# A change to a kernel

A Trainium2 kernel in Tile. Each change is traced through the code before it is run; then its result is given, and at the end why.

## The inputs

From the reference program:

~~~python
D_MODEL = 1024
BATCH = 1
SEQ = 512
DEPTH = 1
EPS = 1e-6
POOL_WINDOWS = (2, 4, 8, 16)
POOL_GROUPS = 4
POOL_WIDTH = D_MODEL // 2
POOL_GROUP_DIM = POOL_WIDTH // POOL_GROUPS
DN_HEADS = 8
DN_HEAD_DIM = 128
DN_WIDTH = DN_HEADS * DN_HEAD_DIM
CONV_WIDTH = 4
CHUNK = 64
PEER_HEADS = 8
N_KEYS = 128
N_EXPERTS = N_KEYS * N_KEYS
PEER_TOPK = 16
PEER_HALF = 128
PEER_QUERY_DIM = 2 * PEER_HALF
PEER_BLOCK = 64
SPLIT_POINTS = (
    POOL_WIDTH,
    POOL_WIDTH + 3 * DN_WIDTH,
    POOL_WIDTH + 4 * DN_WIDTH,
    POOL_WIDTH + 4 * DN_WIDTH + DN_HEADS,
    POOL_WIDTH + 4 * DN_WIDTH + 2 * DN_HEADS,
    POOL_WIDTH + 4 * DN_WIDTH + 2 * DN_HEADS + D_MODEL,
)
IN_COLS = POOL_WIDTH + 4 * DN_WIDTH + 2 * DN_HEADS + 2 * D_MODEL
HEAD_DIM = 64
NSA_HEADS = 8
NSA_KV_HEADS = 2
SWA_HEADS = 8
SWA_KV_HEADS = 2
CMP_BLOCK = 32
CMP_STRIDE = 16
CMP_HIDDEN = 256
SLC_BLOCK = 64
N_SELECT = 16
NSA_WINDOW = 512
SWA_WINDOW = 128
Q_BLOCK = 128
RMS_EPS = 1e-6
NEG = -1e30
def setup_inputs(seed=0):
    out = dict(first_inputs(seed))
    for name, value in second_inputs(seed + 1).items():
        if name != "x":
            out[name + "_2"] = value
    return out
def setup_inputs(seed=0):
    import zlib
    import numpy as np
    out = dict(_drawn_inputs(seed))
    spreads = {}
    factors = {'b_ada_2': 4.03, 'g_post_2': 2.67, 'pe_cmp_k_2': 64.0, 'pe_cmp_v_2': 8.0}
    for name, (base, spread) in spreads.items():
        noise = np.random.default_rng([zlib.crc32(name.encode()), seed]).standard_normal(out[name].shape)
        drawn = base * np.exp(spread * noise) if base else spread * noise
        out[name] = __import__('jax').numpy.asarray(drawn.astype(out[name].dtype))
    for name, factor in factors.items():
        out[name] = (out[name] * factor).astype(out[name].dtype)
    return out
~~~

## The kernel

This version passes the check below. Parts that the changes do not touch are left out, as marked.

~~~python
from contextlib import ExitStack
import numpy as np
import concourse.bass as bass
import concourse.tile as tile
from concourse import mybir
from concourse._compat import with_exitstack
F32 = mybir.dt.float32
F16 = mybir.dt.float16
BF16 = mybir.dt.bfloat16
I32 = mybir.dt.int32
U32 = mybir.dt.uint32
AF = mybir.ActivationFunctionType
ALU = mybir.AluOpType
AX = mybir.AxisListType
PSUM = bass.MemoryType.PSUM
DRAM = bass.MemoryType.DRAM
P = 128
S = 512
D = 1024
KD = 8
NH = 8
# ... lines 22 to 24 left out
PAIRS = [(a, b) for a in range(16) for b in range(16) if (a + 1) * (b + 1) <= 16]
GSC = 16384.0
NPAIR = len(PAIRS)
FIRST = [16, 24, 29, 33, 36, 38, 40, 42, 43, 44, 45, 46, 47, 48, 49, 1000]
PAIR_ROWS = [(0, 1, 16), (1, 1, 8), (2, 1, 5), (3, 1, 4), (4, 1, 3), (5, 3, 2), (8, 8, 1)]
PC = {}
# ... lines 31 to 51 left out
def shape_constants():
    p = np.arange(P)
    c1 = np.zeros((P, NC1), np.float32)
    def put(c, t, name, v):
        o, w = t[name]
        v = np.asarray(v, np.float32)
        c[: v.shape[0], o:o + w] = v.reshape(v.shape[0], w)
# ... lines 59 to 63 left out
    for l in range(7):
        b = 1 << l
        i, j = p[:, None] // b, p[None, :] // b
        lv.append((i % 2 == 1) & (j == i - 1))
# ... lines 68 to 84 left out
    for name, v in (("slope", slopes), ("nslope", -slopes), ("islope", 1 / slopes)):
        put(c2, C2, name, np.broadcast_to(v[None], (P, 8)))
    put(c2, C2, "qs", 0.125 / slopes[np.arange(4)[None] + 4 * (p[:, None] // 64)])
    step = np.append(np.diff([0] + FIRST)[:15], 0)
    c3 = np.concatenate([np.repeat(v, 8) for v in (np.array(FIRST), step, np.arange(16))] + [np.repeat(np.arange(P), 2)])
    return c1, c2, np.broadcast_to(c3[None], (P, c3.size)).astype(np.float16)
# ... lines 91 to 98 stand in the diff
GS, GJ, GT = (0,) * 8 + (1, 1, 1, 1), 200, (0, 0)
K0 = 6.0
URGENT = {"d1": (0, 0), "d": (50, 50), "u": (50, 50)}
TK = (1.5, 1.1, 1.0, 0.8)
@with_exitstack
def tile_model(ctx: ExitStack, tc: tile.TileContext, A, out, dbg=None, stop=None):
# ... lines 105 to 109 left out
    V, G, T = nc.vector, nc.gpsimd, nc.tensor
    side = [V]
    act = nc.scalar.activation
    cp = ctx.enter_context(tc.tile_pool(name="consts", bufs=1))
    res = ctx.enter_context(tc.tile_pool(name="resid", bufs=1))
    xp = ctx.enter_context(tc.tile_pool(name="xparts", bufs=1))
    smp = ctx.enter_context(tc.tile_pool(name="small", bufs=2))
    wp = ctx.enter_context(tc.tile_pool(name="wstream", bufs=1))
    banks = {}
    def psum_pools(stack, **sizes):
        banks.clear()
        for name, bufs in sizes.items():
            banks[name] = stack.enter_context(tc.tile_pool(name="ps" + name, bufs=bufs, space=PSUM))
    ps1 = ExitStack()
    psum_pools(ps1, pm=3, pa=4, pt=1)
    drp = ctx.enter_context(tc.tile_pool(name="dram", bufs=1, space=DRAM))
    phase = ExitStack()
    pools = {}
    def slab(name, shape=(P, 512), dt=F32):
        if pools["s"] is None:
            return pools["x"].tile([P, D], F32, tag="ring", name=name, bufs=RING)[:, :512]
        return pools["s"].tile(list(shape), dt, tag="slab", name=name)
    def ptile(name, shape, dt=F32):
        return pools["p"].tile(list(shape), dt, tag="p", name=name)
    def pm(name="pm", shape=(P, 512)):
        return banks["pm"].tile(list(shape), F32, tag="pm", name=name)
    def pa(name="pa", shape=(P, 512)):
        return banks["pa"].tile(list(shape), F32, tag="pa", name=name)
    hT = res.tile([P, KD, S], F32, name="hT")
    for i in range(4):
        nc.sync.dma_start(hT[:, 2 * i:2 * i + 2, :], A["xT"][:, 2 * i:2 * i + 2, :])
    pc = cp.tile([P, NPC], F32, name="pc")
    nc.scalar.dma_start(pc, A["pc"])
    c1 = cp.tile([P, NC1], F32, name="c1")
    nc.sync.dma_start(c1, A["c1"])
    c3 = cp.tile([P, 5 * P], F16, name="c3")
# ... lines 146 to 165 left out
    def pow2(ss, n, nm):
        sb = ss.bitcast(BF16)
        q = "pt" if "pt" in banks else "pm"
        ps = banks[q].tile([P, 1], F32, tag=q, name="ps_ss")
        for u in range(n):
            T.matmul(ps, ones_b, sb[:, 2 * u + 1:2 * u + 2], start=(u == 0), stop=(u == n - 1))
        mi = smp.tile([P, 1], I32, tag="mi", name="mi", bufs=4)
        V.tensor_scalar(mi, ps.bitcast(I32), 1, 0x7F800000, op0=ALU.logical_shift_right, op1=ALU.bitwise_and)
        sc = smp.tile([P, 2], I32, tag="sc" + nm, name="sc" + nm, bufs=(6 if nm == "w" else 1))
        V.tensor_scalar(sc[:, 0:1], mi, -1.0, float(204 << 23), op0=ALU.mult, op1=ALU.add)
        side[0].tensor_scalar(sc[:, 1:2], mi, 1.0, float(50 << 23), op0=ALU.mult, op1=ALU.add)
        f = sc.bitcast(F32)
        return f[:, 0:1], f[:, 1:2]
    seq, place = [], {}
    def plan(key, src, n, kind, group=None, usplit=False):
        place[key] = len(seq)
        seq.append(dict(key=key, src=src, n=n, kind=kind, group=group or key, usplit=usplit))
    plan("ab", A["w_ab"], 320, "split")
    for u in range(26):
        plan(("in", u), A["w_in"][u], 2048, "split")
        if u >= 14:
            plan(("ada", u - 14), A["w_ada"][u - 14], 2048, "raw")
    for u in range(2):
        plan(("pool_up", u), A["w_pool_up"][u], 2048, "split", group="pool_up")
    for u in range(4):
        plan(("dn_up", u), A["w_dn_up"][u], 2048, "split")
# ... lines 192 to 231 stand in the diff
        plan(("in2", u), A["w_in2"][u], 2048, "split")
    for src in range(2):
        plan(("in2", 2 + src), A["w_in2"][2 + src], 2048, "split")
    for u in range(4, 15):
        plan(("in2", u), A["w_in2"][u], 2048, "split")
    for u in range(2):
        plan(("nsa", u), A["w_o_nsa"][u], 2048, "split")
    for u in range(15, 19):
        plan(("in2", u), A["w_in2"][u], 2048, "split")
    for u in range(2):
        plan(("swa", u), A["w_o_swa"][u], 2048, "split")
    for u in range(4):
        plan(("out", u), A["w_out"][u], 2048, "split")
    members = {}
    for e in seq:
# ... lines 247 to 253 stand in the diff
            e = seq[at["load"]]
            e["raw"] = wp.tile([P, 2048], F32, tag="raw", name="raw", bufs=4)
            nc.sync.dma_start(e["raw"][:, :e["n"]], e["src"])
            at["load"] += 1
        if loads:
            return
        def stat():
            e = seq[at["stat"]]
            at["stat"] += 1
            if e["kind"] == "raw":
                return
            m = members[e["group"]]
            j = m.index(e)
            if j == 0:
                gstat[e["group"]] = smp.tile([P, 4], F32, tag="ss", name="ss", bufs=4)
            junk = wp.tile([P, 2048], BF16, tag="junk", name="junk", bufs=1)
            ss = gstat[e["group"]]
            act(junk[:, :e["n"]], e["raw"][:, :e["n"]], AF.Square, accum_out=ss[:, j:j + 1])
            if j == len(m) - 1:
                s, inv = pow2(ss, len(m), "w")
                for x in m:
                    x["s"], x["inv"] = s, inv
        def split_unit():
            e = seq[at["split"]]
            if e["kind"] != "raw":
                n = e["n"]
# ... lines 280 to 286 stand in the diff
                e["sp"] = sp
            at["split"] += 1
        def ahead(k):
            key = seq[at[k]]["key"]
            name = "d1" if key[0] == "d" and (key[1] < R1 or key[1] // 2 in order[1:2]) else key[0]
            p = URGENT.get(name, (0, 0))[k == "split"]
            return tc.high_priority(p) if p else ExitStack()
        while at["stat"] <= min(i + STAT, len(seq) - 1):
# ... lines 295 to 301 stand in the diff
    def need(key):
        i = place[key]
        advance(i)
        e = seq[i]
        assert e["kind"] == "raw" or "sp" in e, key
        return e
    def raw(key):
        e = need(key)
        return e["raw"][:, :e["n"]]
    def descale(e, isx, k=1.0):
        d = smp.tile([P, 1], F32, tag="dsc", name="dsc", bufs=6)
        side[0].tensor_scalar(d, e["inv"], isx, k, op0=ALU.mult, op1=ALU.mult)
        return d
    def mm3(ps, wh, wl, xh, xl, start, stop):
        T.matmul(ps, wh, xh, start=start, stop=False)
        T.matmul(ps, wh, xl, start=False, stop=False)
        T.matmul(ps, wl, xh, start=False, stop=stop)
    def proj3(ps, e, o, x):
        w = e["sp"].rearrange("p a (c k m) -> p a c k m", c=2, k=KD)
        for k in range(KD):
            mm3(ps, w[:, 0, o, k], w[:, 1, o, k], x[k][0], x[k][1], k == 0, k == KD - 1)
    def norm_add(nm, x, w=None, eng=V):
        n = x.shape[-1]
        sq = slab("sq")[:, :n]
        act(sq, x, AF.Square, scale=1.0 if w is None else w)
        if "acc" in nm:
            eng.tensor_tensor(nm["acc"], nm["acc"], sq, op=ALU.add)
        else:
            nm["acc"] = sq
    def norm_cols(nm):
        nt = nm["acc"].shape[-1] // P
        ps = pa("ps_n", (P, 4))
# ... lines 334 to 336 left out
    def rstd_cols(v):
        r = smp.tile([P, 4], F32, tag="rstd", name="rstd", bufs=6)[:, 0:v.shape[-1]]
        act(r, v, AF.Sqrt, bias=epsc, scale=1.0 / D)
        V.reciprocal(r, r)
        return r
    def cols_bcast(r):
        nt = r.shape[-1]
        ps = pa("ps_nb")
        for i in range(nt):
            T.matmul(ps[:, i * P:i * P + P], r[:, i:i + 1].to_broadcast([P, P]), ident, start=True, stop=True)
        return ps[:, 0:nt * P]
    def weight_bound(wcol, n, nm):
        jk = smp.tile([P, 16], F32, tag="wbj", name="wbj", bufs=1)
        ss = smp.tile([P, 4], F32, tag="wbs", name="wbs", bufs=1)
        V.scalar_tensor_tensor(jk[:, :n], wcol, 1.0, wcol, op0=ALU.mult, op1=ALU.mult, accum_out=ss[:, 0:1])
        return pow2(ss, 1, nm)
    def norm3_scale(wname, nm):
        w = pcol(wname)
        s, inv = weight_bound(w, 8, nm)
        sx = cp.tile([P, 3], F32, name="sx" + nm)
        V.tensor_scalar(sx[:, 0:1], s, 1.0 / 32.0, None, op0=ALU.mult)
        V.tensor_scalar(sx[:, 1:2], inv, 32.0, None, op0=ALU.mult)
        ws = cp.tile([P, 8], F32, name="ws" + nm)
        V.tensor_scalar(ws, w, sx[:, 0:1], None, op0=ALU.mult)
        return ws, sx[:, 1:2], (s, inv)
    def norm3(nm, sl, ws, each=None, pool=False):
        r = cols_bcast(rstd_cols(norm_cols(nm)))
        for k in range(KD):
# ... lines 365 to 384 left out
    pools["s"] = phase.enter_context(tc.tile_pool(name="slab1", bufs=22))
    pools["q"] = phase.enter_context(tc.tile_pool(name="q8", bufs=6))
# ... lines 387 to 391 left out
    ws, isx, _ = norm3_scale("mix_norm_w", "m")
    norm3(nrm, slice(0, S), ws, pool=True)
# ... lines 394 to 396 left out
        ps = pm("ps_in")
# ... lines 398 to 405 left out
    ps = pm("ps_ab")
# ... lines 407 to 420 left out
    def delta_gen(half, q4, k4, v4_):
        h0 = half * 4
        st = None
        yield
        for n in range(NCH):
# ... lines 426 to 429 left out
            cb = lambda t: t[:, n, h0:h0 + 4, None].to_broadcast([P, 4, P])
# ... lines 431 to 435 left out
            for r in range(4):
                g1 = gcol[:, n, h0 + r:h0 + r + 1]
# ... lines 438 to 451 left out
            L = d2
# ... lines 453 to 477 left out
            for l in range(1, 7):
                lm = slab("lm")
                G.tensor_tensor(v4(lm), v4(L), lb(l), op=ALU.mult)
                px = pa("ps_x")
# ... lines 482 to 520 left out
            if n < NCH - 1:
# ... lines 522 to 524 left out
                s2 = slab("st")
# ... lines 526 to 531 left out
                st = s2
# ... lines 533 to 544 left out
        V.scalar_tensor_tensor(ab_[r8], xa_[r8], 0.0, ab_[r8], op0=ALU.max, op1=ALU.add)
# ... lines 546 to 564 left out
        V.tensor_tensor(becol, ecol_g, bcol, op=ALU.mult)
# ... lines 566 to 606 left out
    for _ in range(GJ):
# ... lines 608 to 611 left out
    nc.scalar.dma_start(crow, bass.AP(tensor=A["c"].tensor, offset=A["c"].offset, ap=[[0, P], [1, D]]))
# ... lines 613 to 621 left out
        ps, dsc = in_tile(24 + g)
        steps(1, GT[0])
        t = slab("xa")
        act(t, ps, AF.Copy, scale=dsc)
# ... lines 626 to 631 left out
    def pool_sum(g):
# ... lines 633 to 635 left out
        while sh < win_:
            s2 = slab("psum")
# ... lines 638 to 648 left out
        ps = pa("ps_pool")
        T.matmul(ps, pwt[:, g, :], pds[g], start=True, stop=True)
        o = pds[g]
        act(o, ps, AF.Copy, scale=pcol("pool_scale")[:, g:g + 1])
# ... lines 653 to 656 left out
        act(hi, v, AF.Copy, scale=s)
        V.scalar_tensor_tensor(lo, v, s, hi, op0=ALU.mult, op1=ALU.subtract)
    for h in range(NH):
        ps, dsc = in_tile(28 + h)
# ... lines 661 to 683 left out
        ps = pa("ps_rb")
# ... lines 685 to 689 left out
        G.tensor_tensor(z, z, o, op=ALU.mult)
# ... lines 691 to 694 left out
        ps, dsc = in_tile(36 + j)
# ... lines 696 to 701 left out
        act(t, ps, AF.Sigmoid, scale=dsc)
# ... lines 703 to 747 left out
        V.tensor_scalar(c[:, 1:2], e["inv"], inv, 2.0 ** 16, op0=ALU.mult, op1=ALU.mult)
# ... lines 749 to 751 left out
    for u in range(2):
# ... lines 753 to 756 left out
        for c in range(4):
# ... lines 758 to 760 left out
            dt_ = u * 4 + c
            V.scalar_tensor_tensor(gates[dt_], ps, dsc, gates[dt_], op0=ALU.mult, op1=ALU.mult)
    merged = []
    for u in range(4):
# ... lines 765 to 769 left out
        for c in range(2):
            dt_ = u * 2 + c
# ... lines 772 to 778 left out
            merged.append((t[:, 0], t[:, 1]))
    dump("merged", gates[11])
    ws2, isx2, (s_w, inv_w) = norm3_scale("ffn_norm_w", "f")
    nrm = [{}, {}]
    dscs = {}
    def mix(u, c, sl):
        e = need(("mix", u))
        if u not in dscs:
            dscs[u] = descale(e, rg[:, 1:2])
        o = xs[u * 2 + c][:, sl]
        ps = pm("ps_mo")[:, :sl.stop - sl.start]
        proj3(ps, e, c, [(a[:, sl], b[:, sl]) for a, b in merged])
        V.scalar_tensor_tensor(o, ps, dscs[u], o, op0=ALU.mult, op1=ALU.add)
        for i, h in enumerate((HA, HB)):
# ... lines 793 to 797 left out
    for u in range(2):
        for c in range(2):
            mix(u, c, slice(0, S))
# ... lines 801 to 812 left out
    px = phase.enter_context(tc.tile_pool(name="px", bufs=1))
    pools["x"] = px
    side[0] = G
    stage1 = ExitStack()
    s1 = stage1.enter_context(tc.tile_pool(name="stage1", bufs=1))
    pools["s"] = stage1.enter_context(tc.tile_pool(name="slab2", bufs=14))
    keys = raw("keys").rearrange("p (j m) -> p j m", j=16)
    xrow = px.tile([P, D], F32, tag="row", name="xrow")
    for i in range(2):
        act(xrow[:, i * 512:i * 512 + 512], xps[i], AF.Copy, scale=isx2)
    xnd = [(a[:, P:], b[:, P:]) for a, b in xn]
    vi = s1.tile([P, 2048], F32, name="vi")
    val = vi[:, 0:1024].rearrange("p (t f h k) -> p t f h k", t=4, f=2, h=NH)
    idx = vi.bitcast(U32)[:, 1024:2048].rearrange("p (t f h k) -> p t f h k", t=4, f=2, h=NH)
    def top16(items):
        for v, w, bv, bi in items:
            V.max(bv[:, 0:8], v)
        for v, w, bv, bi in items:
            V.max_index(bi[:, 0:8], bv[:, 0:8], v)
        for v, w, bv, bi in items:
            V.match_replace(w, bv[:, 0:8], v, -3.0e38)
        for v, w, bv, bi in items:
            V.max(bv[:, 8:16], w)
        for v, w, bv, bi in items:
            V.max_index(bi[:, 8:16], bv[:, 8:16], w)
    wk = cp.tile([P, 2], F32, name="wk")
    V.tensor_scalar(wk[:, 0:1], s_w, 2.0 ** -37, None, op0=ALU.mult)
    V.tensor_scalar(wk[:, 1:2], inv_w, 2.0 ** 23, None, op0=ALU.mult)
# ... lines 841 to 886 stand in the diff
        if s < P:
            V.scalar_tensor_tensor(r, r, 1.0, xrow, op0=ALU.mult, op1=ALU.mult, accum_out=rowu[:, s:s + 1])
            if s == P - 1:
                act(rowu, rowu, AF.Gelu)
                V.tensor_tensor(rowg, rowg, rowu, op=ALU.mult)
            return
        s -= P
        g = rowg[:, s:s + 1]
        if not ysum:
            y = pools["2"].tile([P, D], F32, tag="ysum", name="ysum", bufs=1)
            V.tensor_scalar(y, r, g, None, op0=ALU.mult)
# ... lines 898 to 912 stand in the diff
    def rows_done():
        tick(1000)
        y = ysum[0]
        for i in range(2):
            ps = pa("ps_yt")
            for j in range(4):
# ... lines 919 to 988 stand in the diff
        nc.scalar.copy(i2T[:, sl], ps[:, 2 * P:3 * P])
        act(ghT[:, sl], ps[:, 0:P], AF.Copy, scale=GSC)
        V.scalar_tensor_tensor(glT[:, sl], ps[:, 0:P], GSC, ghT[:, sl], op0=ALU.mult, op1=ALU.subtract)
    def gate_chunk(ch):
        stg = [s1.tile([P, 64, 32], F32, tag="stg", name="stg", bufs=3) for _ in range(2)]
        for o8 in range(4):
            t0 = ch * 32 + o8 * 8
            B, Ah, Al = (slab(n_, (P, 4, P, 2), F16) for n_ in ("ohB", "ohA", "ohL"))
            im = iota_m[:, None].to_broadcast([P, 4, P, 2])
            col = lambda t: t[:, t0:t0 + 8].rearrange("p (q e) -> p q e", e=2)[:, :, None, :].to_broadcast([P, 4, P, 2])
            V.tensor_tensor(Ah, im, col(i1T), op=ALU.is_equal)
            V.tensor_tensor(B, im, col(i2T), op=ALU.is_equal)
            V.tensor_tensor(Al, Ah, col(glT), op=ALU.mult)
            A2 = slab("ohH", (P, 4, P, 2), F16)
# ... lines 1003 to 1016 left out
    for j in range(16):
        if j % 2 == 0:
            early(QD[j // 2])
        h, f = divmod(j, 2)
        e = need(("q", j // 2))
        if j < 2:
            if j == 0:
                qps = [pm("ps_q"), pm("ps_q")]
                for sl in (HA, HB):
                    for c in range(2):
                        proj3(qps[c][:, sl], e, c, [(a[:, sl], b[:, sl]) for a, b in xn])
            ps = qps[j]
        else:
            ps = pm("ps_q")
            proj3(ps, e, j % 2, xn)
        if "dsc" not in e:
            e["dsc"] = descale(e, isx2)
        qT = slab("pq")
        act(qT, ps, AF.Copy, scale=e["dsc"])
        ps = pa("ps_sc")
        for tt in range(4):
            T.matmul(ps[:, tt * P:(tt + 1) * P], qT[:, tt * P:(tt + 1) * P], keys[:, j, :], start=True, stop=True)
        sc, sc2 = slab("sc"), slab("sc2")
# ... lines 1040 to 1045 stand in the diff
        gelu[g] = t
    def load_gates(g, q=nc.sync):
        gt = pools["2"].tile([P, TD // 32, 4, 32], F32, tag="gt", name="gt", bufs=2)
        hf, o = divmod(g * 4, 64)
# ... lines 1050 to 1058 stand in the diff
            hi, lo = (v.rearrange("p i (c t) -> p c i t", t=32) for v in (ct[:, 0], ct[:, 1].bitcast(BF16)))
            V.scalar_tensor_tensor(t, gt, ca[:, 0:1], t, op0=ALU.mult, op1=ALU.mult)
# ... lines 1061 to 1083 stand in the diff
                norm_add(nm[2], x, pcol("final_norm_w")[:, dt_:dt_ + 1], eng=G)
            elif piece is None:
                tick(TK[1] if 2 * q >= R1 else TK[2])
    for op in PLAN.split():
        if op == "D":
# ... lines 1089 to 1124 stand in the diff
        t = smp.tile([P, 4], F32, tag="r1b", name="r1b", bufs=2)[:, :n // P]
        V.tensor_tensor(t, r1, r1, op=ALU.mult)
        V.tensor_tensor(t, t, pB, op=ALU.mult)
        r2 = rstd_cols(t)
        V.tensor_tensor(r2, r2, r1, op=ALU.mult)
        t = cols_bcast(r2)
        for k in range(KD):
            v = slab("nv")[:, :n]
            V.scalar_tensor_tensor(v, xs[k][:, sl], gss[:, k:k + 1], t, op0=ALU.mult, op1=ALU.mult)
            act(xn[k][0][:, sl], v, AF.Identity, bias=gss[:, 8 + k:9 + k])
            V.scalar_tensor_tensor(xn[k][1][:, sl], v, gss[:, 8 + k:9 + k], xn[k][0][:, sl],
# ... lines 1136 to 1142 stand in the diff
    lp = phase.enter_context(tc.tile_pool(name="late", bufs=1))
    c2 = lp.tile([P, NC2], F32, name="c2")
    nc.scalar.dma_start(c2, A["c2"])
    def k2(name):
        o, w = C2[name]
        return c2[:, o:o + w]
    def p2(ct):
        e = need(("in2", ct // 2))
        if ct < 2:
            ps = p01[ct]
        else:
            ps = pm("ps_in2")
            proj3(ps, e, ct % 2, xn)
        if "dsc" not in e:
            e["dsc"] = descale(e, ish2)
        return ps, e["dsc"]
    def tproj(ct, nm, f=AF.Copy, k=None):
        ps, dsc = p2(ct)
        if k is not None:
            d = smp.tile([P, 1], F32, tag="dq", name="dq", bufs=2)
# ... lines 1163 to 1165 left out
        act(t, ps, f, scale=dsc)
        return t
    wn = [need(("nat", u)) for u in range(2)]
    ndsc = descale(wn[0], ish2)
    vnat, gnsa = [], []
    def first(sl):
        e = need(("in2", 0))
        for c in range(2):
            proj3(p01[c][:, sl], e, c, [(a[:, sl], b[:, sl]) for a, b in xn])
    for tt in range(4):
        ps = pm("ps_nat")
        for k in range(KD):
            w = wn[k // 4]["sp"][:, :, :4 * 408].rearrange("p a (k m) -> p a k m", k=4)[:, :, k % 4, :]
            sl = slice(tt * P, (tt + 1) * P)
# ... lines 1180 to 1182 left out
            T.matmul(ps[:, 0:408], xl, w[:, 0], start=False, stop=(k == KD - 1))
        t = slab("vnat")
        act(t[:, 0:384], ps[:, 0:384], AF.Copy, scale=ndsc)
        act(t[:, 384:408], ps[:, 384:408], AF.Sigmoid, scale=ndsc)
        vnat.append(t)
        if tt == 2:
            p01 = [pa("ps_in2") for _ in range(2)]
            first(slice(0, 384))
    first(slice(384, 512))
    w1s = {}
    for src in range(2):
        for u in range(2):
            for i in range(4):
                t = slab("cmpw")
                nc.sync.dma_start(t, A["w_cmp1"][src, u][:, i * 512:i * 512 + 512])
# ... lines 1198 to 1200 left out
    nc.scalar.dma_start(wc2, A["w_cmp2"])
# ... lines 1202 to 1204 left out
    for src in range(2):
        ps, dsc = p2(src)
        pk = lp.tile([P, 2, S], F32, tag="pack", name="pack", bufs=2)
        for g in range(2):
            gs = slice(g * 64, g * 64 + 64)
# ... lines 1210 to 1218 left out
    psum_pools(ps2, pm=2, pa=3, pp=2, po=1)
# ... lines 1220 to 1252 left out
    def cmp_probs(qt):
        qsl = slice(qt * P, qt * P + P)
        pg = [pa("ps_c"), pa("ps_c")]
        for r in range(4):
            for g in range(2):
                gs = slice(g * 64, g * 64 + 64)
# ... lines 1259 to 1261 left out
        for g in range(2):
            g4 = lambda t: t.rearrange("p (r c) -> p r c", r=4)
            V.tensor_tensor(g4(s_[:, g * 124:g * 124 + 124]), g4(pg[g][:, 0:124]),
                            cmp_dist[:, qt, None, :].to_broadcast([P, 4, 31]), op=ALU.add)
        s3 = s_[:, 0:248].rearrange("p (h c) -> p h c", h=NH)
# ... lines 1267 to 1269 left out
        V.tensor_tensor(s3, s3, bc(mx), op=ALU.subtract)
# ... lines 1271 to 1277 left out
        V.tensor_tensor(s3, s3, bc(l_), op=ALU.mult)
# ... lines 1279 to 1294 left out
    def scores_a(j, qt):
        nk = (qt + 1) * P
# ... lines 1297 to 1320 left out
    def values_a(j, qt, po):
        nk = (qt + 1) * P
        mx, ss = state.pop((j, qt))
        nm = smp.tile([P, 2, 2], F32, tag="nma", name="nma", bufs=2)
        l_ = smp.tile([P, 2, 2], F32, tag="la", name="la", bufs=2)
        V.tensor_tensor(nm, mx, nsl[:, None, HP(j)].to_broadcast([P, 2, 2]), op=ALU.mult)
        for br in range(2):
            for e in range(2):
                act(ss[br, e][:, :nk], ss[br, e][:, :nk], AF.Exp, bias=nm[:, br, e:e + 1],
                    scale=2.0 ** -(j + 4 * e + 1), accum_out=l_[:, br, e:e + 1])
        V.reciprocal(l_, l_)
        gates_ = vnat[qt][:, 392:408].rearrange("p (b h) -> p b h", b=2)[:, :, HP(j)]
        V.tensor_tensor(l_, l_, gates_, op=ALU.mult)
# ... lines 1334 to 1355 left out
    def scores_b(j):
        mx = smp.tile([P, 4, 2], F32, tag="mxb", name="mxb", bufs=2)
        ss = {}
        for q2 in range(2):
            pss = [pa("ps_s"), pa("ps_s")]
            for qt in (q2 * 2, q2 * 2 + 1):
                kt0 = max(qt - 1, 0)
                nk = (qt + 1 - kt0) * P
# ... lines 1364 to 1367 left out
            for e in range(2):
                ss[q2, e] = s_ = slab("s")
                for qt in (q2 * 2, q2 * 2 + 1):
                    nk = P if qt == 0 else 256
                    c = qt % 2 * 256
                    V.tensor_tensor_reduce(out=s_[:, c:c + nk], in0=pss[e][:, c:c + nk], in1=k2("dist_swa")[:, -nk:],
                                           scale=1.0, scalar=-3.0e38, op0=ALU.add, op1=ALU.max,
                                           accum_out=mx[:, qt, e:e + 1])
        state[j, "b"] = (mx, ss)
    def values_b(j, po):
        mx, ss = state.pop((j, "b"))
        b4 = lambda t: t[:, None, HP(j)].to_broadcast([P, 4, 2])
        nm = smp.tile([P, 4, 2], F32, tag="nmb", name="nmb", bufs=2)
        l_ = smp.tile([P, 4, 2], F32, tag="lb", name="lb", bufs=2)
        es = smp.tile([P, 4, 2], F32, tag="esb", name="esb", bufs=2)
        V.tensor_tensor(mx, mx, b4(sinks), op=ALU.max)
        V.tensor_tensor(nm, mx, b4(nsl), op=ALU.mult)
        for qt in range(4):
            for e in range(2):
                nk = P if qt == 0 else 256
# ... lines 1388 to 1392 left out
        V.tensor_tensor(l_, l_, es, op=ALU.add)
        V.reciprocal(l_, l_)
        for q2 in range(2):
# ... lines 1396 to 1398 left out
            for e in range(2):
                for qt in (q2 * 2, q2 * 2 + 1):
                    nk = P if qt == 0 else 256
# ... lines 1402 to 1414 left out
        V.tensor_scalar(d, dsc, 0.5, None, op0=ALU.mult)
# ... lines 1416 to 1418 left out
        ps, dsc = p2(zc + 2 * j + ab)
        d = half(dsc)
        t = slab("zt")
        act(t, ps, AF.Tanh, scale=d)
        V.scalar_tensor_tensor(t, t, 1.0, ps, op0=ALU.add, op1=ALU.mult)
# ... lines 1424 to 1427 left out
        V.scalar_tensor_tensor(t, t, d, po, op0=ALU.mult, op1=ALU.mult)
# ... lines 1429 to 1432 left out
        ps, dsc = p2(21 + i)
        t = slab("mgate")
        act(t, ps, AF.Tanh, scale=half(dsc))
# ... lines 1436 to 1442 left out
    pos = {}
    for i, (j, x) in enumerate(units):
        if i + 1 < len(units):
            scores(units[i + 1])
        if x in (0, "b"):
            pos[j] = po = banks["po"].tile([P, 512], F32, tag="po", name="ps_o")
# ... lines 1449 to 1465 left out
    for i in range(2):
        s_, inv = pow2(o_ss[i], 4, f"o{i}")
# ... lines 1468 to 1479 left out
    for ab, nm in enumerate(("nsa", "swa")):
        for u in range(2):
# ... lines 1482 to 1492 left out
            for c in range(4):
# ... lines 1494 to 1496 left out
                dt_ = u * 4 + c
# ... lines 1498 to 1515 left out
        ps = pm("ps_out")[:, :sl.stop - sl.start]
# ... lines 1517 to 1543 left out
def layout(i):
    f = lambda a: np.asarray(a)
    L = {}
# ... lines 1547 to 1562 left out
    for nm in ("a_log", "dt_bias"):
        o, _ = PC[nm]
# ... lines 1565 to 1571 left out
    xa, qkv, z, be, al, ga, gb = np.split(w, [512, 3584, 4608, 4616, 4624, 5648], axis=1)
    t = _tiles(qkv)
    order = [part * 8 + half * 4 + r for half in range(2) for part in range(3) for r in range(4)]
# ... lines 1575 to 1582 left out
    L["w_query"] = _units(_tiles(f(i["peer_w_query"])[0]), 2)
# ... lines 1584 to 1588 left out
    up = f(i["peer_up"])[0].reshape(64, 2, P, D)
# ... lines 1590 to 1602 left out
    nat = np.concatenate([kvs[:, 128:], kvw[:, 128:], kvb[:, 128:], gn], 1)
# ... lines 1604 to 1626 left out
~~~

## The check

Each version is built for the chip and then run in the instruction-level simulator with its race detector on. The run must end, and the outputs must be finite and agree with the reference within bounds. A version can fail by a data race, a semaphore race, a deadlock, NaN or inf, wrong values, a read of memory that it has not written, or a refusal by the build. The simulator fills memory that was never written with NaN and refuses most reads of bytes that still belong to an earlier tile. Tile gives a tile its slot at its first write; tiles of one tag take their slots in the order in which the code first writes them, while other ready work may be reordered; a deadlock over slots is found when the kernel is built. The race detector takes semaphore waits and drains, with what follows from them, as order. Queue order serves between TensorE's matmuls and transposes, except in the row-tile case below; on another engine it does not order a compute instruction's write after an earlier compute instruction's read, whatever the distance. It also counts as data races, when nothing orders them, two engines on one PSUM bank and 32-partition quadrant, reads included; two matmuls from different row tiles of one tiling mode into one bank and quadrant; and two Pool instructions in which different Q7 cores both read or both write the same 16 partitions, the cores being counted from each operand's start partition. A wait on an engine's compute instruction covers its earlier compute instructions. Most reads of SBUF or PSUM bytes last written under another tensor's name are refused, padding included.

## Change 1, to the kernel above

~~~diff
--- before.py
+++ after.py
@@ -91,8 +91,9 @@
 R1 = 20
 TD = 384
 RING = 4
+SPB = 3
 GB = 3
-PLAN = "s0 D s1 D g0 D g1 D g2 D g3 D s2 D g4 D g5 D g6 D g7 D s3 g8 D g9 g10 D g11"
+PLAN = "D s1 D g0 D g1 D g2 D g3 D s2 D g4 D g5 D g6 D g7 D s3 g8 D g9 g10 D g11"
 QD = (0, 1, 1, 1, 1, 1, 1, 1)
 SL3 = 40
 DEC = 17
@@ -192,40 +193,45 @@
     for u in range(4):
         plan(("mix", u), A["w_mix_out"][u], 2048, "split")
     plan("keys", A["keys"], 2048, "raw")
-    nd = 0
-    for u in range(8):
-        for g in range(nd, nd + QD[u]):
-            for v in range(2):
-                plan(("d", g, v), A["down"][g * 2 + v], 2048, "split", group=("d", g))
-        nd += QD[u]
-        plan(("q", u), A["w_query"][u], 2048, "split")
     order, fresh = [], list(range(R1 // 2, 16))
     for i in range(R1 // 2):
         order.append(i)
         while fresh and len(order) * R1 < (i + 1) * 32:
             order.append(fresh.pop(0))
-    events = [("D", g) for g in range(R1)]
-    prep = lambda q: [("D" if g >= R1 else "L", g) for g in (2 * q, 2 * q + 1)]
-    pre = {i: prep(q) for i, q in enumerate(order)}
-    for i in range(16):
-        if i == 0:
-            events += pre[0] + [("C", order[0])] + [e for e in pre[1] if e[0] == "D"]
-            if pre[1][0][0] == "L":
-                events += pre[1]
+    early_ = lambda q: 2 * q < R1
+    halves_ = lambda q: [("D", g, u) for g in (2 * q, 2 * q + 1) for u in range(2)]
+    slots = [[[] for _ in range(4)] for _ in order]
+    for i, q in enumerate(order):
+        if i > 1 and not early_(q):
+            free = [s for w in slots[i - 2:i - 1] for s in w]
+            for j, x in enumerate(halves_(q)):
+                free[j * len(free) // 4].append(x)
+    stage2 = [("L", order[0])] + ([("L", order[1])] if early_(order[1]) else halves_(order[1])) + [("C", order[0])]
+    for i, q in enumerate(order):
         if i + 1 < 16:
-            events.append(("C", order[i + 1]))
-        if i + 2 < 16 and pre[i + 2][0][0] == "L":
-            events += pre[i + 2]
-        events.append(("U", order[i]))
-        if i + 2 < 16 and pre[i + 2][0][0] == "D":
-            events += pre[i + 2]
-    for e, g in events[nd:]:
-        if e == "D":
-            for u in range(2):
-                plan(("d", g, u), A["down"][g * 2 + u], 2048, "split", group=("d", g))
-        elif e == "U":
-            for u in range(4):
-                plan(("u", g, u), A["up"][g * 4 + u], 2048, "split", usplit=g != order[15] or u < 2)
+            stage2.append(("C", order[i + 1]))
+        if i + 2 < 16 and early_(order[i + 2]):
+            stage2.append(("L", order[i + 2]))
+        for u in range(4):
+            stage2 += [("U", q, u)] + slots[i][u]
+    def plan_down(g, u):
+        plan(("d", g, u), A["down"][g * 2 + u], 2048, "split")
+    nd = 0
+    for u in range(8):
+        for g in range(nd, nd + QD[u]):
+            plan_down(g, 0)
+            plan_down(g, 1)
+        nd += QD[u]
+        plan(("q", u), A["w_query"][u], 2048, "split")
+    for g in range(nd, R1):
+        plan_down(g, 0)
+        plan_down(g, 1)
+    for x in stage2:
+        if x[0] == "D":
+            plan_down(*x[1:])
+        elif x[0] == "U":
+            q, u = x[1:]
+            plan(("u", q, u), A["up"][q * 4 + u], 2048, "split", usplit=q != order[15] or u < 2)
     for u in range(2):
         plan(("nat", u), A["w_nat"][u], 4 * 408, "split", group="nat")
     for u in range(2):
@@ -247,7 +253,7 @@
         members.setdefault(e["group"], []).append(e)
     at = {"load": 0, "stat": 0, "split": 0}
     LOAD, STAT, SPLIT = 3, 3, 1
-    gstat = {}
+    gstat, hold = {}, [place["nat", 0]]
     rq = {"t": -K0, "in": 0, "out": 0}
     def advance(i, loads=False, split=0):
         while at["load"] <= min(i + LOAD, len(seq) - 1):
@@ -280,7 +286,7 @@
                 if e["usplit"]:
                     sp = pools["2"].tile([P, 2, 2048], F16, tag="usp", name="usp", bufs=2)
                 else:
-                    sp = wp.tile([P, 2, 2048], F16, tag="sp", name="sp", bufs=3)
+                    sp = wp.tile([P, 2, 2048], F16, tag="sp", name="sp", bufs=SPB)
                 act(sp[:, 0, :n], e["raw"][:, :n], AF.Copy, scale=e["s"])
                 rq["lo"] = V.scalar_tensor_tensor(sp[:, 1, :n], e["raw"][:, :n], e["s"], sp[:, 0, :n],
                                                   op0=ALU.mult, op1=ALU.subtract)
@@ -295,7 +301,7 @@
             with ahead("stat"):
                 stat()
         while at["split"] <= min(i + (split or SPLIT), len(seq) - 1):
-            if seq[at["split"]]["kind"] != "raw" and "s" not in seq[at["split"]]:
+            if seq[at["split"]]["kind"] != "raw" and "s" not in seq[at["split"]] or at["split"] == hold[0]:
                 break
             with ahead("split"):
                 split_unit()
@@ -841,46 +847,39 @@
     first_, step_, iota_ = (c3[:, i * P:(i + 1) * P].rearrange("p (a h) -> p a h", h=NH) for i in range(3))
     ged = drp.tile([R1, P, 4 * TD], F32, name="gedram")
     rowg = px.tile([P, P], F32, name="rowg")
-    rowi = px.tile([P, P], I32, name="rowi")
+    rowi = [px.tile([P, 64], I32, name="rowi") for _ in range(2)]
     rowu = px.tile([P, P], F32, name="rowu")
     iota_m = c3[:, 3 * P:].rearrange("p (m e) -> p m e", e=2)
     selT = s1.tile([P, 4, TD], F16, name="selT")
     i1T, i2T, ghT, glT = (selT[:, i] for i in range(4))
     gd = drp.tile([TD // 32, 2, P, 64, 32], F32, name="gdram")
-    rows_on = []
+    lim = [0]
     gelu, gts, cexp, csg, yds = {}, {}, {}, {}, {}
-    last = [0]
-    def expert_down(g):
-        if g < R1:
-            t = s1.tile([P, TD // 32, 4, 32], F32, tag="gelu", name="gelu", bufs=2)
-        else:
-            t = pools["2"].tile([P, TD // 32, 4, 32], F32, tag="gelu", name="gelu", bufs=GB)
-        gs = None
-        for i in range(4):
-            e = need(("d", g, i // 2))
-            last[0] = place["d", g, i // 2]
-            if gs is None:
-                gs = descale(e, isx2)
-                cs = smp.tile([P, 2], F32, tag="cs", name="cs", bufs=R1 + 4)
-                G.tensor_scalar(cs[:, 0:1], e["s"], wk[:, 0:1], None, op0=ALU.mult)
-                G.tensor_scalar(cs[:, 1:2], e["inv"], wk[:, 1:2], None, op0=ALU.mult)
-                csg[g] = cs
+    def expert_down(g, u):
+        if u == 0:
+            pool, n = (s1, 2) if g < R1 else (pools["2"], GB)
+            gelu[g] = pool.tile([P, TD // 32, 4, 32], F32, tag="gelu", name="gelu", bufs=n)
+        t, e = gelu[g], need(("d", g, u))
+        gs = descale(e, isx2)
+        if g // 2 not in csg:
+            csg[g // 2] = smp.tile([P, 2, 4], F32, tag="cs", name="cs", bufs=R1 // 2 + 3)
+        cs, j = csg[g // 2], g % 2 * 2 + u
+        G.tensor_scalar(cs[:, 0, j:j + 1], e["s"], wk[:, 0:1], None, op0=ALU.mult)
+        G.tensor_scalar(cs[:, 1, j:j + 1], e["inv"], wk[:, 1:2], None, op0=ALU.mult)
+        for c in range(2):
             ps = pm("ps_d")
-            proj3(ps[:, :TD], e, i % 2, xnd)
-            act(t[:, :, i], ps[:, :TD].rearrange("p (c t) -> p c t", t=32), AF.Gelu, scale=gs)
-            if rows_on:
-                tick(TK[0] if g >= R1 else TK[3], 2 * P if g >= R1 else P - 1)
-        if g < R1:
-            nc.scalar.dma_start(ged[g], t.rearrange("p c i t -> p (c i t)"))
-        else:
-            gelu[g] = t
-    LAG = 3
+            proj3(ps[:, :TD], e, c, xnd)
+            act(t[:, :, 2 * u + c], ps[:, :TD].rearrange("p (c t) -> p c t", t=32), AF.Gelu, scale=gs)
+            tick(TK[0] if g >= R1 else TK[3])
+        if g < R1 and u:
+            nc.scalar.dma_start(ged[g], gelu.pop(g).rearrange("p c i t -> p (c i t)"))
+    LAG = RING - 1
     rows_, ysum = {}, []
     def fetch(s):
         r = px.tile([P, D], F32, tag="ring", name="ring", bufs=RING)
         src = A["down_rows"] if s < P else A["up_rows"]
         G.indirect_dma_start(out=r, out_offset=None, in_=src,
-                             in_offset=bass.IndirectOffsetOnAxis(ap=rowi[:, s % P:s % P + 1], axis=0))
+                             in_offset=bass.IndirectOffsetOnAxis(ap=rowi[s % P // 64][:, s % 64:s % 64 + 1], axis=0))
         rows_[s] = r
     def row_step(s):
         r = rows_.pop(s)
@@ -898,15 +897,16 @@
             ysum.append(y)
         else:
             V.scalar_tensor_tensor(ysum[0], r, g, ysum[0], op0=ALU.mult, op1=ALU.add)
-    def tick(n, most=2 * P):
-        rq["t"] = min(rq["t"] + n, most)
-        while rq["in"] < LAG:
-            fetch(rq["in"])
-            rq["in"] += 1
-        while rq["out"] < min(int(rq["t"]), 2 * P):
-            while rq["in"] <= min(rq["out"] + LAG, 2 * P - 1):
+    def tick(n):
+        if not lim[0]:
+            return
+        rq["t"] = min(rq["t"] + n, lim[0])
+        while rq["out"] < int(rq["t"]) or rq["in"] < LAG:
+            while rq["in"] <= min(rq["out"] + LAG, lim[0] - 1):
                 fetch(rq["in"])
                 rq["in"] += 1
+            if rq["out"] >= int(rq["t"]):
+                break
             with tc.issue_after(rq["ins" if "ins" in rq else "lo"].ins):
                 row_step(rq["out"])
             rq["out"] += 1
@@ -919,70 +919,73 @@
                 T.transpose(ps[:, j * P:(j + 1) * P], y[:, (i * 4 + j) * P:(i * 4 + j + 1) * P], ident)
             o = hT[:, i * 4:i * 4 + 4, 0:P]
             V.tensor_tensor(o, o, ps.rearrange("p (j m) -> p j m", j=4), op=ALU.add)
-    ev = list(events)
+    done = [0]
     def early(n=1):
         for _ in range(n):
-            if ev[0] == ("D", R1 - 1) or ev[0][1] < R1 and ev[0][0] == "D":
-                expert_down(ev.pop(0)[1])
+            expert_down(done[0], 0)
+            expert_down(done[0], 1)
+            done[0] += 1
     def over_a(o, a, b, op):
-        V.tensor_tensor(o, a, b[:, :, None, :].to_broadcast([P, 16, 16, NH]), op=op)
+        V.tensor_tensor(o, a, b[:, :, None, :].to_broadcast([P, 16, 16, b.shape[-1]]), op=op)
     def sum_a(o, t):
         n = 8
         while n:
             d = t[:, 0:n] if n > 1 else o
             V.tensor_tensor(d if n > 1 else o[:, None], t[:, 0:n], t[:, n:2 * n], op=ALU.add)
             n //= 2
-    def select(tt):
-        ih = smp.tile([P, 2, 16, NH], F16, tag="ih", name="ih", bufs=1)
-        V.tensor_copy(ih, idx[:, tt].rearrange("p f h k -> p f k h"))
-        di = smp.tile([P, 16, NH], F16, tag="di", name="di", bufs=1)
+    def select(tt, h0=0, h1=NH):
+        nh, hs = h1 - h0, slice(h0, h1)
+        nk = nh * 16
+        ih = smp.tile([P, 2, 16, nh], F16, tag="ih", name="ih", bufs=1)
+        V.tensor_copy(ih, idx[:, tt, :, hs].rearrange("p f h k -> p f k h"))
+        di = smp.tile([P, 16, nh], F16, tag="di", name="di", bufs=1)
         V.memset(di[:, 15], 0.0)
         V.tensor_tensor(di[:, 0:15], ih[:, 0, 1:16], ih[:, 0, 0:15], op=ALU.subtract)
-        cand = slab("cand")[:, :NH * NPAIR].rearrange("p (h c) -> p h c", h=NH)
+        cand = slab("cand")[:, :nh * NPAIR].rearrange("p (h c) -> p h c", h=nh)
         o = 0
         for a0, na, nb in PAIR_ROWS:
             n = na * nb
-            shp = [P, NH, na, nb]
+            shp = [P, nh, na, nb]
             V.tensor_tensor(cand[:, :, o:o + n].rearrange("p h (a b) -> p h a b", a=na),
-                            val[:, tt, 0, :, a0:a0 + na, None].to_broadcast(shp),
-                            val[:, tt, 1, :, None, 0:nb].to_broadcast(shp), op=ALU.add)
+                            val[:, tt, 0, hs, a0:a0 + na, None].to_broadcast(shp),
+                            val[:, tt, 1, hs, None, 0:nb].to_broadcast(shp), op=ALU.add)
             o += n
         tp = slab("tp")
-        top = tp[:, 0:P].rearrange("p (h k) -> p h k", h=NH)
-        ex = tp[:, P:2 * P].rearrange("p (h k) -> p h k", h=NH)
-        pos = tp.bitcast(U32)[:, 3 * P:4 * P].rearrange("p (h k) -> p h k", h=NH)
-        c2_ = slab("cand2").rearrange("p (h c) -> p h c", h=NH)
-        top16([(cand[:, h, :], c2_[:, h, :NPAIR], top[:, h], pos[:, h]) for h in range(NH)])
-        p16, st, i1, i2 = (smp.tile([P, 16, NH], F16, tag=t, name=t, bufs=1) for t in ("p16", "st", "i1", "i2"))
+        top = tp[:, 0:nk].rearrange("p (h k) -> p h k", h=nh)
+        ex = tp[:, P:P + nk].rearrange("p (h k) -> p h k", h=nh)
+        pos = tp.bitcast(U32)[:, 3 * P:3 * P + nk].rearrange("p (h k) -> p h k", h=nh)
+        c2_ = slab("cand2")[:, :nh * 64].rearrange("p (h c) -> p h c", h=nh)
+        top16([(cand[:, h, :], c2_[:, h, :NPAIR], top[:, h], pos[:, h]) for h in range(nh)])
+        p16, st, i1, i2 = (smp.tile([P, 16, nh], F16, tag=t, name=t, bufs=1) for t in ("p16", "st", "i1", "i2"))
         ge, t1, t2 = (s1.tile([P, 64, 32], F32, tag="stg", name="stg", bufs=3).rearrange("p i t -> p (i t)")
-                      .bitcast(F16)[:, 0:2048].rearrange("p (a k h) -> p a k h", a=16, k=16) for _ in range(3))
-        each = lambda t: t[:, None].to_broadcast([P, 16, 16, NH])
+                      .bitcast(F16)[:, 0:256 * nh].rearrange("p (a k h) -> p a k h", a=16, k=16) for _ in range(3))
+        each = lambda t: t[:, None].to_broadcast([P, 16, 16, nh])
         V.tensor_copy(p16, pos.rearrange("p h k -> p k h"))
-        over_a(ge, each(p16), first_, ALU.is_ge)
-        over_a(t2, ge, step_, ALU.mult)
+        over_a(ge, each(p16), first_[:, :, 0:nh], ALU.is_ge)
+        over_a(t2, ge, step_[:, :, 0:nh], ALU.mult)
         over_a(t1, ge, di, ALU.mult)
         sum_a(st, t2)
         sum_a(i1, t1)
         V.tensor_tensor(st, p16, st, op=ALU.subtract)
-        V.tensor_tensor(i1, i1, ih[:, 0, 0:1].to_broadcast([P, 16, NH]), op=ALU.add)
-        over_a(ge, each(st), iota_, ALU.is_equal)
+        V.tensor_tensor(i1, i1, ih[:, 0, 0:1].to_broadcast([P, 16, nh]), op=ALU.add)
+        over_a(ge, each(st), iota_[:, :, 0:nh], ALU.is_equal)
         over_a(t2, ge, ih[:, 1], ALU.mult)
         sum_a(i2, t2)
-        V.tensor_tensor(ex, top, top[:, :, 0:1].to_broadcast([P, NH, 16]), op=ALU.subtract)
+        V.tensor_tensor(ex, top, top[:, :, 0:1].to_broadcast([P, nh, 16]), op=ALU.subtract)
         act(ex, ex, AF.Exp)
-        sm = smp.tile([P, NH, 1], F32, tag="sm", name="sm", bufs=1)
+        sm = smp.tile([P, nh, 1], F32, tag="sm", name="sm", bufs=1)
         V.tensor_reduce(sm, ex, AX.X, ALU.add)
         V.reciprocal(sm, sm)
-        w = rowg if tt == 0 else tp[:, P:2 * P]
-        V.tensor_tensor(w.rearrange("p (h k) -> p h k", h=NH), ex, sm.to_broadcast([P, NH, 16]), op=ALU.mult)
+        w = rowg[:, h0 * 16:h1 * 16] if tt == 0 else tp[:, P:2 * P]
+        V.tensor_tensor(w.rearrange("p (h k) -> p h k", h=nh), ex, sm.to_broadcast([P, nh, 16]), op=ALU.mult)
         if tt == 0:
             V.tensor_scalar(i1, i1, float(P), None, op0=ALU.mult)
-            V.tensor_tensor(rowi.rearrange("p (h k) -> p k h", h=NH), i1, i2, op=ALU.add)
+            V.tensor_tensor(rowi[h0 // 4].rearrange("p (h k) -> p k h", h=nh), i1, i2, op=ALU.add)
             return
         sl = slice((tt - 1) * P, tt * P)
         ps = pa("ps_tr")
         for i, v in enumerate((i1, i2)):
-            V.tensor_copy(tp[:, (2 + i) * P:(3 + i) * P].rearrange("p (h k) -> p k h", h=NH), v)
+            V.tensor_copy(tp[:, (2 + i) * P:(3 + i) * P].rearrange("p (h k) -> p k h", h=nh), v)
         for i in range(3):
             T.transpose(ps[:, i * P:(i + 1) * P], tp[:, (1 + i) * P:(2 + i) * P], ident)
         nc.scalar.copy(i1T[:, sl], ps[:, P:2 * P])
@@ -1040,6 +1043,9 @@
         nc.scalar.copy(sc, ps)
         top16([(sc[:, tt * P:(tt + 1) * P], sc2[:, tt * P:(tt + 1) * P], val[:, tt, f, h], idx[:, tt, f, h])
                for tt in range(4)])
+        if j % 8 == 7:
+            select(0, j // 8 * 4, j // 8 * 4 + 4)
+            lim[0] = 64 + j // 8 * 64
     def load_gelu(g):
         t = pools["2"].tile([P, TD // 32, 4, 32], F32, tag="gelu", name="gelu", bufs=GB)
         nc.sync.dma_start(t.rearrange("p c i t -> p (c i t)"), ged[g])
@@ -1050,9 +1056,11 @@
         q.dma_start(gt.rearrange("p c i t -> p c (i t)"), gd[:, hf, :, o:o + 4, :].rearrange("c p i t -> p c (i t)"))
         gts[g] = gt
     def combine(*gs):
-        ca, cb = (csg[g] for g in gs)
-        V.tensor_tensor(ca[:, 0:1], ca[:, 0:1], cb[:, 0:1], op=ALU.min)
-        V.tensor_tensor(ca[:, 1:2], ca[:, 1:2], cb[:, 1:2], op=ALU.max)
+        cs = csg[gs[0] // 2]
+        ca = smp.tile([P, 2], F32, tag="ca", name="ca", bufs=3)
+        V.tensor_reduce(ca[:, 0:1], cs[:, 0], AX.X, ALU.min)
+        V.tensor_reduce(ca[:, 1:2], cs[:, 1], AX.X, ALU.max)
+        csg[gs[0] // 2] = ca
         for g in gs:
             t, gt = gelu.pop(g), gts.pop(g)
             ct = pools["2"].tile([P, 2, 4, TD], F16, tag="cexp", name="cexp", bufs=4)
@@ -1061,23 +1069,23 @@
             nc.scalar.copy(hi, t)
             V.tensor_tensor(lo, t, hi, op=ALU.subtract)
             cexp[g] = ct
-    def expert_up(q, piece=None, nm=None):
+    def expert_up(q, u, piece=None, nm=None):
         sl = piece or slice(0, TD)
         n = sl.stop - sl.start
-        for dt_ in range(KD):
-            e = need(("u", q, dt_ // 2))
-            if (q, dt_ // 2) not in yds:
-                yds[q, dt_ // 2] = smp.tile([P, 1], F32, tag="yd", name="yd", bufs=5)
-                G.tensor_tensor(yds[q, dt_ // 2], e["inv"], csg[2 * q][:, 1:2], op=ALU.mult)
+        e = need(("u", q, u))
+        if (q, u) not in yds:
+            yds[q, u] = smp.tile([P, 1], F32, tag="yd", name="yd", bufs=5)
+            G.tensor_tensor(yds[q, u], e["inv"], csg[q][:, 1:2], op=ALU.mult)
+        w8 = e["sp"].rearrange("p a (i m) -> p a i m", i=8)
+        for dt_ in (2 * u, 2 * u + 1):
             ps = pm("ps_u") if piece and dt_ % 2 else pa("ps_u")
-            w8 = e["sp"].rearrange("p a (i m) -> p a i m", i=8)
             for i in range(8):
                 ct = cexp[2 * q + i // 4]
                 w = w8[:, :, i, dt_ % 2 * P:(dt_ % 2 + 1) * P]
                 ch, cl = ct[:, 0, i % 4, sl], ct[:, 1, i % 4, sl].bitcast(BF16)
                 mm3(ps[:, :n], w[:, 0], w[:, 1], ch, cl, i == 0, i == 7)
             o = xs[dt_][:, P + sl.start:P + sl.stop]
-            rq["ins"] = V.scalar_tensor_tensor(o, ps[:, :n], yds[q, dt_ // 2], o, op0=ALU.mult, op1=ALU.add)
+            rq["ins"] = V.scalar_tensor_tensor(o, ps[:, :n], yds[q, u], o, op0=ALU.mult, op1=ALU.add)
             if nm is not None:
                 x = xs[dt_][:, nm[0]]
                 norm_add(nm[1], x)
@@ -1089,36 +1097,35 @@
             early()
         elif op[0] == "s":
             select(int(op[1:]))
-            if op == "s0":
-                rows_on.append(1)
         else:
             gate_chunk(int(op[1:]))
-    while ev[0][0] == "D" and ev[0][1] < R1:
-        early()
+    early(R1 - done[0])
     stage1.close()
     pools["2"] = phase.enter_context(tc.tile_pool(name="stage2", bufs=1))
     pools["s"] = None
     nU, lg = 0, [g for q in order for g in (2 * q, 2 * q + 1)]
     for g in lg[:2]:
         load_gates(g, nc.scalar)
-    for e_, g in ev:
-        if e_ == "D":
-            expert_down(g)
-        elif e_ == "L":
-            load_gelu(g)
-        elif e_ == "C":
-            combine(2 * g, 2 * g + 1)
+    lim[0] = 2 * P
+    for x in stage2:
+        if x[0] == "D":
+            expert_down(*x[1:])
+        elif x[0] == "L":
+            load_gelu(2 * x[1])
+            load_gelu(2 * x[1] + 1)
+        elif x[0] == "C":
+            combine(2 * x[1], 2 * x[1] + 1)
             nU += 2
-            for x in lg[nU:nU + 2]:
-                load_gates(x)
-        elif e_ == "U":
-            if g != order[15]:
-                expert_up(g)
+            for g in lg[nU:nU + 2]:
+                load_gates(g)
+        elif x[1] != order[15]:
+            expert_up(*x[1:])
     rows_done()
     x2s = []
     for sl, pc_ in ((slice(0, 384), slice(0, 256)), (slice(384, 512), slice(256, 384))):
         nm = (sl, {}, {})
-        expert_up(order[15], pc_, nm)
+        for u in range(4):
+            expert_up(order[15], u, pc_, nm)
         n = sl.stop - sl.start
         pA, pB = norm_cols(nm[1]), norm_cols(nm[2])
         r1 = rstd_cols(pA)
@@ -1136,7 +1143,7 @@
                                    op0=ALU.add, op1=ALU.subtract)
         x2s.append((sl, r1))
     phase.close()
-    side[0] = V
+    side[0], hold[0] = V, None
     if stop == "peer":
         return
     pools["s"] = phase.enter_context(tc.tile_pool(name="slab3", bufs=SL3))
~~~

### Trace

1. The diff, in order.
 - Constants: `SPB = 3` and a PLAN without `s0`.
 - Plan: each down half gets its own group, and `stage2` replaces `events`.
 - `hold` stops splitting at `place["nat", 0]`.
 - `sp` takes `bufs=SPB`.
 - `rowi` turns from one [P, 128] tile into two [P, 64] tiles in `px`; `lim` replaces `rows_on`.
 - `expert_down(g, u)` works in halves; tag `cs` is [P, 2, 4] with 13 bufs.
 - `fetch` indexes `rowi[s % P // 64]`; `tick` is capped by `lim[0]`.
 - `select` takes a head range and is called at j = 7 and j = 15.
 - `combine` adds tag `ca`; `expert_up` takes `u`.
 - The stage-2 loop is rewritten, and `hold` is cleared at the end.

2. Plan order against use. `QD` sums to 8, and `for g in range(nd, R1)` adds 8..19, two units each. `early(QD[j // 2])` runs before each query unit at even j, and PLAN contains twelve `D` (8 + 12 = 20). After that `stage2` drives both the plan and the calls. `order` starts 0, then 10 (1*20 < 32), then 1. The two walks agree.

3. Unit statistics. Each `d` half is now its own group, so `pow2(ss, 1, "w")` allocates one `sc` per half. `STAT` runs three ahead, so roughly four or five are live out of 6, the same density as the `u` units. `s` exists two steps before `SPLIT` needs it. `hold[0]` only breaks the split loop at the first `nat` unit; the keys before it are below that index. `need` for any earlier unit is satisfied. It is cleared before `need(("nat", u))`. This closes.

4. `cs` and `ca`. `csg[g // 2]` gets columns j = g % 2 * 2 + u, which runs 0..3, so all four are written before `V.tensor_reduce(ca[:, 0:1], cs[:, 0], AX.X, ALU.min)`. Ten early pairs plus the late pairs fit in 13, because `combine` releases them. `ca` with 3 bufs has at most two live: combine of `order[i + 1]` comes before the ups of `order[i]`. This closes.

5. `gelu` in stage 2, GB = 3. `stage2` begins with L 0 (tiles for g = 0 and 1), then halves of pair 10 (g = 20 and 21), then C 0. Tile g = 21 is the fourth and needs g = 0's slot, whose reader `combine(0, 1)` is later in code. Is this a cycle? `combine(0, 1)` needs `gelu[0]`, `gelu[1]`, two `gt` loads, `csg[0]` and `cexp` slots, none of which depends on g = 21. Other ready work may be reordered, so the copies can be scheduled before the stalled activation. This closes under that rule.

6. `select` at half width. nh = 4, nk = 64. `cand` is 4*NPAIR wide, `cand2` is 256, `top` is 0:64, `ex` is 128:192, `pos` is 384:448. `first_[:, :, 0:nh]` is [P, 16, 4] and broadcasts to [P, 16, 16, 4]. The views `ge`, `t1`, `t2` take 1024 F16 out of 4096. At j = 7, h = 3 and f = 1 are written, so heads 0..3 have both factors. At j = 15, heads 4..7 do. `rowg[:, 0:64]` and then `rowg[:, 64:128]` are filled. Legal and written.

7. `rowi`. The line is `rowi = [px.tile([P, 64], I32, name="rowi") for _ in range(2)]`, and `px` is opened with `bufs=1`. No `tag` and no `bufs` are given. The default tag comes from the name, and tiles of one tag share the pool's bufs, which is 1 here. Both tiles therefore have tag `rowi` and one slot. The code elsewhere fits this reading: `name="sx" + nm` and `name="ws" + nm` are varied per call in the bufs=1 pool `cp`, and lists of several tiles such as `stg` pass `bufs=3`.

8. First writes. `select(0, 0, 4)` writes `rowi[h0 // 4]` = `rowi[0]` at j = 7 and takes the slot. `select(0, 4, 8)` writes `rowi[1]` at j = 15. It can have the slot only once `rowi[0]` is released, after all of its accessors.

9. Who reads `rowi[0]`? `fetch(s)` uses `rowi[s % P // 64]`. For s = 0 the index is 0; for s = 63 it is 0; for s = 64 it is 1; for s = 127 it is 1; for s = 128 it is 0 again (128 % 128 = 0); for s = 191 it is 0; for s = 192 it is 1. So `rowi[0]` has readers up to s = 191, issued once `lim[0] = 2 * P` in stage 2.

10. Could the readers s = 128..191 run before `rowi[1]` is written? Each fetch writes a `ring` tile, tag `ring`, 4 bufs, first written in code order. `fetch(128)` comes after `fetch(64)`, which gathers with offsets from `rowi[1]`. With four slots, row 128's tile needs slots freed by `row_step(124)`, whose fetch itself reads `rowi[1]`. So:
 - `rowi[1]`'s first write waits for release of `rowi[0]`;
 - that release waits for `fetch(191)`;
 - `fetch(191)` waits, through the ring, for fetches 64..127;
 - those wait for `rowi[1]`'s write.
 The circle is closed and holds on every ordering. `row_step(128)` also needs `rowg` times the Gelu of `rowu`, made from rows 0..127, 64..127 among them, which adds a second arc.

11. Does a line break the circle? The old code had a single [P, 128] `rowi`, so there was no second claimant. Nothing in the printed lines gives the second tile its own tag or raises the bufs of `px`. The remaining doubt is whether the builder distinguishes equal names in one pool, which the stated default does not suggest.

12. `tick` under `lim`. At lim = 64, `min(rq["out"] + LAG, 63)` bounds fetches to 63, so `rowi[1]` is not read before j = 15 in code order. `rq["t"]` begins at -6 and `int` of it is negative, so only the first `LAG` fetches are reached. The inner while fetches up to index out + 3, four rows in four ring slots, and the loop breaks. No unwritten read.

13. `ysum` and the Gelu. `s == P - 1` performs the Gelu on `rowu`, all 128 columns written by then. `rows_done` ticks 1000 with lim 256, so all 256 rows finish. No fault apart from the slot.

14. Weighing. Halved selection, per-half statistics and reordered stage 2 hold in the printed lines. The two `rowi` tiles on one slot, with the first still read after the second is needed, form a slot cycle independent of schedule. It is met when the kernel is built, before any value or race could be seen. The forecast is a deadlock over slots.

Verdict before the run: it deadlocks (chance of passing: 12 in 100).

### Result

The version deadlocked.

~~~text
DeadlockException: Deadlock detected!
Tile rowi_5483 (needed by I-7744, InstTensorTensor from kernel.py::983) is waiting for a slot of tag 'rowi' (without tag= or offset=, a tile's tag is its name) of pool 'px' (bufs=1); all of that tag's slots are held by rowi_5482.
Tile i1_7966 (needed by I-7982, InstTensorTensor from kernel.py::934) is waiting for a slot of tag 'i1' (without tag= or offset=, a tile's tag is its name) of pool 'small' (bufs=1); all of that tag's slots are held by i1_7712.
Tile i2_7967 (needed by I-7990, InstTensorTensor from kernel.py::934) is waiting for a slot of tag 'i2' (without tag= or offset=, a tile's tag is its name) of pool 'small' (bufs=1); all of that tag's slots are held by i2_7713.
Tile ih_9306 (needed by I-9307, InstTensorCopy from kernel.py::940) is waiting for a slot of tag 'ih' (without tag= or offset=, a tile's tag is its name) of pool 'small' (bufs=1); all of that tag's slots are held by ih_7909.
Tile di_10699 (needed by I-10700, InstMemset from kernel.py::942) is waiting for a slot of tag 'di' (without tag= or offset=, a tile's tag is its name) of pool 'small' (bufs=1); all of that tag's slots are held by di_9308.
Tile ps_d_11766 (needed by I-11767, InstMatmult from kernel.py::322) is waiting for a slot of tag 'pm' of pool 'pspm' (bufs=3); all of that tag's slots are held by ps_d_11649, ps_d_11680, ps_d_11735.
Tile raw_12088 (needed by I-12089, InstDMACopy from kernel.py::262) is waiting for a slot of tag 'raw' (without tag= or offset=, a tile's tag is its name) of pool 'wstream' (bufs=4); all of that tag's slots are held by raw_11716, raw_11803, raw_11889, raw_12009.
Tile ring_11965 (needed by I-11968, InstDMACopy from kernel.py::881) is waiting for a slot of tag 'ring' (without tag= or offset=, a tile's tag is its name) of pool 'px' (bufs=4); all of that tag's slots are held by ring_11848, ring_11879, ring_11884, ring_11934.
[cut]
~~~

## Trying a fix

Steps 7 to 10 hold: rowi_5483, written by I-7744 at line 983, waits for the one `rowi` slot in `px`, held by rowi_5482. The waits for `i1`, `i2`, `ih` and `di` follow in later selects; the message is cut. Each half needs its own slot.

~~~diff
--- before.py
+++ after.py
@@ -848,5 +848,5 @@
     ged = drp.tile([R1, P, 4 * TD], F32, name="gedram")
     rowg = px.tile([P, P], F32, name="rowg")
-    rowi = [px.tile([P, 64], I32, name="rowi") for _ in range(2)]
+    rowi = [px.tile([P, 64], I32, name=f"rowi{i}") for i in range(2)]
     rowu = px.tile([P, P], F32, name="rowu")
     iota_m = c3[:, 3 * P:].rearrange("p (m e) -> p m e", e=2)
~~~

Distinct names give two tags, so the second half is written while the first stays live for rows 128 to 191. Together they take the 512 bytes per partition of the old single tile. The risk is a second cycle that this one hid, chiefly `gelu` with GB = 3, where tile 21 waits for `combine(0, 1)`. That combine needs nothing from tile 21, and `ca` and `cs` have enough slots, so a pass is expected. Chance of passing: 80 in 100.

The patched version passed the check.

The pass confirms the shared slot as the fault, with no second deadlock behind it, `gelu` included; it was a simulator run, so nothing was shown on a chip. The patch cures the fault for the check. It adds no order and gives up no part of the change: each half of `rowi` keeps its own tile.

## Why change 1 failed

The rule is printed in the message: a tile without `tag=` or `offset=` takes its name as its tag, and the tiles of a tag share its slots, one here from `bufs=1`. A later tile then has to wait for the last reader of the earlier one. Before the change a single [P, 128] `rowi` was the only claimant, so rows 128 to 255 could reread it freely.

On a chip. The build stops while the instructions are being ordered, so no program exists and nothing reaches a chip.

The trace in hindsight. The forecast was right; steps 7 to 10 decided it, by the true cause. Step 2 is false in "`QD` sums to 8", in "adds 8..19" and in "twelve `D` (8 + 12 = 20)": `QD` sums to 7, the loop adds 7..19, and PLAN holds thirteen `D`, which still makes 20, so the two walks do agree. Step 12 is false in "only the first `LAG` fetches are reached": with `rq["out"]` 0 and `LAG` 3 the inner bound is 3 inclusive, so four rows are fetched, as its next sentence says. The message settles step 11's doubt about equal names.

To carry over. When more tiles share a tag, which without `tag=` or `offset=` is the name, than the tag has slots, check whether some use of an earlier tile depends, directly or through other slots, on the first write of a later tile that needs its slot.
